# A change to a kernel

A Trainium2 kernel in raw Bass. Each change is traced through the code before it is run; then its result is given, and at the end why.

## The inputs

From the reference program:

~~~python
D_MODEL = 1024
BATCH = 1
SEQ = 256
DEPTH = 4
N_MIXERS = 3
GRID_W = 64
FFN_HIDDEN = -(-8 * D_MODEL // (3 * 256)) * 256
RMS_EPS = 1e-6
LRU_WIDTH = D_MODEL
LRU_HEADS = 8
LRU_BLOCK = LRU_WIDTH // LRU_HEADS
LRU_CONV_W = 4
LRU_C = 8.0
NA_HEADS = 16
NA_HEAD_DIM = D_MODEL // NA_HEADS
NA_WIN_ROWS = 8
NA_WIN_COLS = 16
NEG_INF = -1e30
SC_CONV_W = 3
kernel_name = 'hybrid_lru_natten_shortconv_encoder'
_drawn_inputs = setup_inputs
def setup_inputs(seed: int = 0) -> dict:
    key = jax.random.key(seed)
    ks = jax.random.split(key, 20)
    n_a = (DEPTH + 2) // 3
    n_b = (DEPTH + 1) // 3
    n_c = DEPTH // 3
    f32 = jnp.float32
    def nrm(k, shape, s):
        return jax.random.normal(k, shape, f32) * s
    u = jax.random.uniform(ks[12], (n_a, 2, LRU_WIDTH), f32, 0.9, 0.999)
    p = u ** (1.0 / LRU_C)
    lru_lambda = jnp.log(p) - jnp.log1p(-p)
    return {
        'x': nrm(ks[0], (BATCH, SEQ, D_MODEL), 1.0),
        'c': nrm(ks[1], (BATCH, D_MODEL), 1.0),
        'ada_w': nrm(ks[2], (DEPTH, D_MODEL, 6 * D_MODEL), D_MODEL ** -0.5),
        'ada_b': nrm(ks[3], (DEPTH, 6 * D_MODEL), 0.01),
        'norm_g': 1.0 + nrm(ks[4], (DEPTH, 4, D_MODEL), 0.05),
        'ffn_w_gu': nrm(ks[5], (DEPTH, D_MODEL, 2 * FFN_HIDDEN), D_MODEL ** -0.5),
        'ffn_w_down': nrm(ks[6], (DEPTH, FFN_HIDDEN, D_MODEL), FFN_HIDDEN ** -0.5),
        'lru_w_in': nrm(ks[7], (n_a, D_MODEL, 2 * LRU_WIDTH), D_MODEL ** -0.5),
        'lru_conv_w': nrm(ks[8], (n_a, LRU_CONV_W, LRU_WIDTH), LRU_CONV_W ** -0.5),
        'lru_conv_b': nrm(ks[9], (n_a, LRU_WIDTH), 0.01),
        'lru_gate_w': nrm(ks[10], (n_a, 2, 2, LRU_HEADS, LRU_BLOCK, LRU_BLOCK), LRU_BLOCK ** -0.5),
        'lru_gate_b': nrm(ks[11], (n_a, 2, 2, LRU_WIDTH), 0.01),
        'lru_lambda': lru_lambda,
        'lru_w_out': nrm(ks[13], (n_a, LRU_WIDTH, D_MODEL), LRU_WIDTH ** -0.5),
        'na_w_qkv': nrm(ks[14], (n_b, D_MODEL, 3 * D_MODEL), D_MODEL ** -0.5),
        'na_rpb': nrm(ks[15], (n_b, NA_HEADS, 2 * NA_WIN_ROWS - 1, 2 * NA_WIN_COLS - 1), 0.02),
        'na_w_o': nrm(ks[16], (n_b, D_MODEL, D_MODEL), D_MODEL ** -0.5),
        'sc_w_in': nrm(ks[17], (n_c, D_MODEL, 3 * D_MODEL), D_MODEL ** -0.5),
        'sc_conv_w': nrm(ks[18], (n_c, SC_CONV_W, D_MODEL), SC_CONV_W ** -0.5),
        'sc_w_out': nrm(ks[19], (n_c, D_MODEL, D_MODEL), D_MODEL ** -0.5),
    }
def setup_inputs(seed=0):
    import zlib
    import numpy as np
    out = dict(_drawn_inputs(seed))
    spreads = {}
    factors = {'lru_conv_b': 4.549, 'lru_gate_b': 23.604, 'na_rpb': 8.0}
    for name, (base, spread) in spreads.items():
        noise = np.random.default_rng([zlib.crc32(name.encode()), seed]).standard_normal(out[name].shape)
        drawn = base * np.exp(spread * noise) if base else spread * noise
        out[name] = __import__('jax').numpy.asarray(drawn.astype(out[name].dtype))
    for name, factor in factors.items():
        out[name] = (out[name] * factor).astype(out[name].dtype)
    return out
~~~

## The kernel

This version passes the check below. Parts that the changes do not touch are left out, as marked.

~~~python
import concourse.bass as bass
import numpy as np
from concourse import mybir
from concourse.alu_op_type import AluOpType as ALU
from contextlib import ExitStack
P = 128
D_MODEL, SEQ, DEPTH = 1024, 256, 4
KC = D_MODEL // P
TT = SEQ // P
HALF = 512
FFN_HIDDEN = 2816
FC = FFN_HIDDEN // P
# ... lines 13 to 15 left out
HEADS, HEAD_DIM = 16, 64
GRID_W, ROWS = 64, 4
RPB_ROWS, RPB_COLS = 15, 31
BAND = 6
NEG = -1e30
# ... lines 21 to 31 left out
ADA_HEAD = 2 * D_MODEL // ADA_COLS
def _layout():
    layers, b, q, act, split_norms = [], 0, 0, 0, 0
    for i, kind in enumerate(KINDS):
        mix = dict(b=b, q=q, act=act, split_norms=split_norms, up=MIX_UP[kind], mid=MIX_MID[kind])
        mix["out"] = b + mix["up"] + mix["mid"]
        b, q = mix["out"] + OUT_BLOCKS, q + mix["up"]
        if kind != LRU:
            act, split_norms = act + KC, split_norms + 1
        ffn = dict(b=b, act=act, split_norms=split_norms, up=FC)
# ... lines 42 to 75 left out
def encoder(nc, stream, ada, cols, x_in, norm_g, ada_b, rpb, out):
# ... lines 77 to 79 left out
    with ctx:
        def sb(name, shape, dtype=f32):
            return ctx.enter_context(nc.sbuf_tensor(name, shape, dtype))
        def sem(name):
            return ctx.enter_context(nc.semaphore(name))
        base = -(-nc.sbuf_base // 32) * 32
# ... lines 86 to 90 left out
        at_h_lo, at_act_hi = base + KC * chunk, base + 2 * KC * chunk
# ... lines 92 to 94 left out
        h_plain = over("h_plain", [P, KC, SEQ], base)
        wide = [P, 2, GROUP, SEQ]
        lru_r = [over("lru_r0", wide, at_act_hi + KC * chunk), over("lru_r1", wide, base)]
# ... lines 98 to 101 left out
        bands = [over("band0", [P, HEADS // 2, BAND, GRID_W], at_act_hi + KC * chunk),
                 over("band1", [P, HEADS // 2, BAND, GRID_W], at_act_lo + KC * chunk)]
        probs = over("probs", [P, 4, TT, SEQ], base)
        probs_t = over("probs_t", [P, 4, TT, SEQ], at_h_lo)
        ada_head = [over(f"ada_head{i}", [P, KC, ADA_COLS], base + i * KC * ADA_COLS * 4)
                    for i in range(ADA_HEAD)]
        at_w_hi = base + (2 * KC + 2 * FC) * chunk + SLOTS * BLOCK * 4
# ... lines 109 to 121 left out
        tok = buf_a[:, :].rearrange("p (t d) -> p t d", t=TT)
        feat_a = buf_a[:, :].rearrange("p (k s) -> p k s", k=KC)
        feat_b = buf_b[:, :].rearrange("p (k s) -> p k s", k=KC)
        feat_c = buf_c[:, :].rearrange("p (k s) -> p k s", k=KC)
        lru_a = [buf_a[:, :].rearrange("p (d n s) -> p d n s", d=2, n=GROUP), lru_a1]
        values = buf_c[:, :].rearrange("p (t d) -> p t d", t=TT)
        gate_row = sb("gate_row", [P, D_MODEL])
        bias_row = sb("bias_row", [P, D_MODEL])
        norm_row = sb("norm_row", [P, D_MODEL])
        side = sb("side", [P, SLOTS, SEQ])
        prod = sb("prod", [P, SLOTS, SEQ])
        junk = sb("junk", [P, 4, HALF], bf16)
        col = sb("col", [P, COLS])
        c_act = sb("c_act", [P, KC])
        mod_row = sb("mod_row", [2 * KC, P])
        mod_col = sb("mod_col", [P, 2 * KC])
        scale_col = sb("scale_col", [P, KC])
        lam_n = N_LRU * 2 * KC
        soft = sb("soft", [P, 6, lam_n])
        stat = sb("stat", [P, 24])
        sq_m, sq_x, rs_m, rs_x, part = (stat[:, c:c + n] for c, n in
                                        ((0, 4), (4, 4), (8, TT), (10, TT), (12, TT)))
        minus_half, ones = stat[:, 14:15], stat[:, 15:16]
        smax = sb("smax", [P, 4, TT])
        sneg = sb("sneg", [P, 4, TT])
        ssum = sb("ssum", [P, 4, TT])
        sinv = sb("sinv", [P, 4, TT])
        ident = sb("ident", [P, P])
        up = ctx.enter_context(nc.psum_tensor("up", [P, 4, HALF], f32))
        down = ctx.enter_context(nc.psum_tensor("down", [P, TT, 2, HALF], f32))
        mod_dram = nc.dram_tensor("mod_scratch", [ADA_BLOCKS, ADA_COLS], f32)
        mod_rows = mod_dram.ap().rearrange("a (o c) -> a o c", o=1)
        raw_in = [sem(f"raw_in{s}") for s in range(SLOTS)]
        hi_ready, lo_ready, block_used = sem("hi_ready"), sem("lo_ready"), sem("block_used")
        cols_in, x_loaded = sem("cols_in"), sem("x_loaded")
        ada_in, ada_head_in = sem("ada_in"), [sem(f"ada_head_in{i}") for i in range(ADA_HEAD + 1)]
        ada_early_in = [sem(f"ada_early_in{i}") for i in range(EARLY_SLOTS)]
        head_step, head_ready = sem("head_step"), sem("head_ready")
        acc_step, acc_ready, acc_free = sem("acc_step"), sem("acc_ready"), sem("acc_free")
        mod_out, mod_row_in, rows_in = sem("mod_out"), sem("mod_row_in"), sem("rows_in")
        mod_t_done, mod_col_step, mod_col_ready = sem("mod_t_done"), sem("mod_col_step"), sem("mod_col_ready")
        sum_turn = sem("sum_turn")
        gate_sum_ready, gate_row_ready = sem("gate_sum_ready"), sem("gate_row_ready")
        ident_ready, consts_ready, c_ready = sem("ident_ready"), sem("consts_ready"), sem("c_ready")
        soft_exp, soft_step = sem("soft_exp"), sem("soft_step")
        sq_m_ready, sq_x_ready = sem("sq_m_ready"), sem("sq_x_ready")
        part_ready, rs_m_ready, rs_x_ready = sem("part_ready"), sem("rs_m_ready"), sem("rs_x_ready")
        delta_ready, x_ready, xn_ready, xn_act_ready = (
            sem("delta_ready"), sem("x_ready"), sem("xn_ready"), sem("xn_act_ready"))
        xt_done, h_ready, h_hi_ready, h_lo_even, h_lo_odd = (
            sem("xt_done"), sem("h_ready"), sem("h_hi_ready"), sem("h_lo_even"), sem("h_lo_odd"))
        up_free, down_done = sem("up_free"), sem("down_done")
        side_ready = sem("side_ready")
        prod_ready, act_hi_ready, act_lo_ready = sem("prod_ready"), sem("act_hi_ready"), sem("act_lo_ready")
        conv_ready, conv_step = sem("conv_ready"), sem("conv_step")
# ... lines 177 to 183 stand in the diff
        block = ctx.enter_context(nc.Block())
        def wait(eng, s, value):
            if not isinstance(value, int) or value > 0:
                eng.wait_ge(s, value)
        def each_block(eng, first, n, body):
            b, end = first, first + n
            while b < end and (b % SLOTS or b < SLOTS):
                body(b, b % SLOTS, b // SLOTS)
                b += 1
            rounds = (end - b) // SLOTS
            if rounds > 1:
                with eng.Fori(b // SLOTS, b // SLOTS + rounds) as r:
                    for s in range(SLOTS):
                        body(r * SLOTS + s, s, r)
                b += rounds * SLOTS
            while b < end:
                body(b, b % SLOTS, b // SLOTS)
                b += 1
        def straight(eng, first, n, body):
            for b in range(first, first + n):
                body(b, b % SLOTS, b // SLOTS)
        def quarters():
            for n in range(4):
                yield n, n // 2, n % 2, slice((n % 2) * HALF, (n % 2 + 1) * HALF)
        def norm_bank(v):
            s = first_slot(v)
            banks = [up[:, 3, :], up[:, (s + 1) % SLOTS, :], up[:, (s + 2) % SLOTS, :], down[:, 0, 0, :]]
            return [banks[k // 2][:, (k % 2) * SEQ:(k % 2 + 1) * SEQ] for k in range(KC)]
        def first_slot(v):
            return LAYERS[v // 2][1 + v % 2]["b"] % SLOTS
        @block.sync
        def _(sp):
            lrus = [1]
            def load(m, s):
                if isinstance(m, int) and m >= SLOTS and plain(m - SLOTS):
                    sp.wait_ge(block_used, m - SLOTS + 1)
                elif not isinstance(m, int) or m >= SLOTS:
                    sp.wait_ge(lo_ready, splits(m - SLOTS, lrus[0]))
                sp.dma_start(raw[:, s, :], stream[m]).then_inc(raw_in[s], 16)
            def load_ada(a):
                wait(sp, acc_ready, a - ADA_HEAD)
                sp.dma_start(ada_raw[:, :, :], ada[a]).then_inc(ada_in, 16)
            sp.dma_start(col[:, :], cols).then_inc(cols_in, 16)
            for t in range(TT):
                sp.dma_start(x[:, t, :], x_in[t * P:(t + 1) * P, :]).then_inc(x_loaded, 16)
            for a in range(ADA_HEAD):
                sp.dma_start(ada_head[a][:, :, :], ada[a]).then_inc(ada_head_in[a], 16)
            by_chunk = ada[ADA_HEAD].rearrange("p (k c) -> p k c", k=KC)
            sp.dma_start(ada_raw[:, :, 0:P], by_chunk[:, :, 0:P]).then_inc(ada_head_in[ADA_HEAD], 16)
            for s in range(SLOTS - 1):
                load(s, s)
            sp.dma_start(ada_raw[:, :, P:], by_chunk[:, :, P:]).then_inc(ada_in, 16)
            load(SLOTS - 1, SLOTS - 1)
            def load_early(a):
                i = (a - ADA_HEAD - 1) % EARLY_SLOTS
# ... lines 239 to 277 left out
        def _(pe):
# ... lines 279 to 287 left out
            def first_modulation(columns):
                for j in columns:
                    a, m = divmod(j, ADA_COLS // P)
                    src = ada_head[a] if a < ADA_HEAD else ada_raw
# ... lines 292 to 295 left out
                    for k in range(1 if 0 < a < ADA_HEAD else KC):
                        rhs = ones if 0 < a < ADA_HEAD else c_act[:, k:k + 1]
                        last = nc.tensor.matmul(up[:, first_slot(0), j:j + 1], src[:, k, m * P:(m + 1) * P],
# ... lines 299 to 301 left out
            def transpose_modulation(v):
                pe.wait_ge(mod_row_in, 16 * v)
                nc.tensor.transpose(up[:, first_slot(v), 0:2 * KC], mod_row[:, :], ident[0:2 * KC, 0:2 * KC])\
# ... lines 305 to 317 left out
            def up_phase(norms, b0, n, free, q0):
                def body(b, s, r):
# ... lines 320 to 325 left out
                    for k in range(KC):
                        if first:
                            pe.wait_ge((h_lo_even, h_lo_odd)[k % 2], KC // 2 * norms + k // 2 + 1)
                        for o in range(2):
                            c0 = (2 * k + o) * P
                            last = three(up[:, s, o * SEQ:(o + 1) * SEQ], s, (h_hi, h_lo), k,
# ... lines 332 to 353 left out
            def lru(v, mix, li):
                def loaded(b):
                    pe.wait_ge(raw_in[b % SLOTS], 16 * (b // SLOTS + 1))
                for n in range(KC):
# ... lines 358 to 360 left out
                    for k in range(KC):
                        if n == 0:
                            pe.wait_ge(h_ready, KC * v + k + 1)
                        for o in range(2):
                            c0 = (2 * k + o) * P
                            last = nc.tensor.matmul(up[:, b % SLOTS, o * SEQ:(o + 1) * SEQ],
# ... lines 367 to 401 left out
            def attention(mix):
                def scores(h):
                    p0, n = HEAD_DIM * (h % 2), h // 2
                    if h == 0:
                        pe.wait_ge(up_free, mix["q"] + mix["up"])
                    wait(pe, score_ready, TT * (h - 1))
                    for t in range(TT):
                        last = nc.tensor.matmul(up[:, h % 2, t * SEQ:(t + 1) * SEQ],
# ... lines 410 to 413 left out
                def transpose_probs(h):
                    pe.wait_ge(probs_ready, TT * (h + 1))
                    wait(pe, pt_ready, h - 1)
                    for t in range(TT):
                        for kt in range(TT):
                            last = nc.tensor.transpose(
                                up[:, 2 + h % 2, kt * SEQ + t * P:kt * SEQ + (t + 1) * P],
# ... lines 421 to 433 left out
                pe.wait_ge(v_ready, 4)
                for h in range(HEADS + 3):
                    if h < HEADS:
                        scores(h)
                    if 2 <= h <= HEADS + 1:
# ... lines 439 to 445 left out
            for i, (kind, mix, ffn) in enumerate(LAYERS):
# ... lines 447 to 458 left out
                else:
                    up_phase(mix["split_norms"], mix["b"], mix["up"], up_free, mix["q"])
                if kind == ATTENTION:
                    down_phase((h_hi, h_lo), mix["b"] + mix["up"], mix["mid"], 0, v_done, None)
# ... lines 463 to 467 left out
                up_phase(ffn["split_norms"], ffn["b"], ffn["up"], prod_ready, ffn["prod"])
                down_phase((act_hi, act_lo), ffn["out"], FFN_DOWN, ffn["act"], down_done, act_lo_ready)
        @block.scalar
        def _(act):
# ... lines 472 to 496 left out
            def modulated(v):
                src = norm_bank(v)
                act.wait_ge(mod_col_ready, v + 1)
                for k in range(KC):
                    act.wait_ge(xt_done, KC * v + (k | 1) + 1)
                    dst = h_plain if v % 2 == 0 and LAYERS[v // 2][0] == LRU else feat_b
                    nc.scalar.activation(dst[:, k, :], src[k], ACT.Identity,
                                         scale=scale_col[:, k:k + 1], bias=mod_col[:, k:k + 1])\
                        .then_inc(h_ready, 1)
            def ffn_up(ffn):
                def body(b, s, r):
                    j = b - ffn["b"]
                    act.wait_ge(block_used, b + 1)
                    nc.scalar.activation(side[:, s, :], up[:, s, 0:SEQ], ACT.Silu).then_inc(side_ready, 1)
# ... lines 511 to 513 left out
                each_block(act, ffn["b"], ffn["up"], body)
# ... lines 515 to 518 left out
            def lru(mix, li):
                c0 = COL_LRU + li * LRU_COLS
                def conv(n):
                    b = lru_block(mix, n)
                    s = b % SLOTS
                    act.wait_ge(block_used, b + 1)
                    nc.scalar.activation(feat_c[:, n, :], up[:, s, 0:SEQ], ACT.Gelu_apprx_tanh)
                    nc.scalar.activation(feat_b[:, n, :], up[:, s, SEQ:2 * SEQ], ACT.Identity,
                                         scale=col[:, c0 + 2 * KC + n:c0 + 2 * KC + n + 1],
                                         bias=col[:, c0 + 4 * KC + n:c0 + 4 * KC + n + 1])\
                        .then_inc(conv_ready, 1)
                    round_block(b + SLOTS, s, b // SLOTS + 1)
                def sigmoids(g):
                    b = lru_gates(mix, g)
                    for m in range(2 * GROUP):
                        if m < 2 * GROUP - 1:
                            act.wait_ge(gates_done, (2 * li + g) * (2 * GROUP - 1) + m + 1)
                        else:
                            act.wait_ge(block_used, b + 1)
                        n, d = GROUP * g + m // 2, m % 2
                        bank = down[:, (m % 4) // 2, m % 2, :]
                        for o, dst in ((0, lru_r[g]), (1, lru_i[g])):
                            cb = c0 + (5 + 2 * d + o) * KC + n
                            last = nc.scalar.activation(dst[:, d, m // 2, :], bank[:, o * SEQ:(o + 1) * SEQ],
                                                        ACT.Sigmoid, bias=col[:, cb:cb + 1])
                        last.then_inc(gates_free, 1)
                    round_block(b + SLOTS, b % SLOTS, b // SLOTS + 1)
                def decays(g):
                    act.wait_ge(y_ready, 2 * KC * li + 2 * GROUP * (g + 1))
                    if g == 1:
                        act.wait_ge(w_ready, 4 * li + 2)
                        act.wait_ge(scans_done, 2 * li + 1)
                    for d in range(2):
                        y = lru_r[g][:, d, :, :]
                        nc.scalar.activation(lru_sq[:, d, :, :], y, ACT.Exp, scale=-2.0).then_inc(decay_ready, 1)
                        nc.scalar.activation(lru_a[g][:, d, :, :], y, ACT.Exp, scale=-1.0).then_inc(decay_ready, 1)
                        act.wait_ge(decay_ready, 12 * li + 6 * g + 3 * d + 2)
                        nc.scalar.activation(y, y, ACT.Tanh).then_inc(decay_ready, 1)
                def roots(g):
                    for d in range(2):
                        act.wait_ge(w_ready, 4 * li + 2 * g + d + 1)
                        nc.scalar.activation(lru_r[g][:, d, :, :], lru_r[g][:, d, :, :], ACT.Sqrt)\
                            .then_inc(root_ready, 1)
                for n in range(GROUP):
                    conv(n)
                sigmoids(0)
                decays(0)
                conv(GROUP)
                roots(0)
                for n in range(GROUP + 1, KC):
                    conv(n)
                sigmoids(1)
                decays(1)
                roots(1)
                act.wait_ge(acc_ready, 1 + EARLY)
# ... lines 574 to 594 stand in the diff
                    if n < 3:
                        act.wait_ge(v_done, n + 1)
                    else:
                        act.wait_ge(block_used, mix["out"])
                    nc.scalar.activation(values[:, n // 2, (n % 2) * HALF:(n % 2 + 1) * HALF],
                                         down[:, n // 2, n % 2, :], ACT.Copy).then_inc(v_ready, 1)
                for h in range(HEADS + 4):
                    if h < HEADS:
                        act.wait_ge(neg_ready, h + 1)
                        for t in range(TT):
                            nc.scalar.activation(probs[:, h % 4, t, :], probs[:, h % 4, t, :], ACT.Exp,
                                                 bias=sneg[:, h % 4, t:t + 1],
                                                 accum_out=ssum[:, h % 4, t:t + 1]).then_inc(exp_ready, 1)
                    if 2 <= h <= HEADS + 1:
                        g = h - 2
                        act.wait_ge(pt_done, g + 1)
                        wait(act, pv_done, g - 3)
                        nc.scalar.activation(by_row(probs_t[:, g % 4, :, :].rearrange("p t s -> p (t s)")),
                                             by_row(up[:, 2 + g % 2, :])[:, :, ::-1], ACT.Copy)\
                            .then_inc(pt_ready, 1)
                    if h >= 5 and h % 2 == 1:
                        n = (h - 5) // 2
                        act.wait_ge(pv_done, 2 * n + 2)
                        nc.scalar.activation(act_hi[:, n, :], down[:, (n % 4) // 2, n % 2, 0:SEQ],
                                             ACT.Copy).then_inc(act_hi_ready, 1)
            def short_conv(mix):
                def pair(b, s, r):
                    n = b - mix["b"]
                    act.wait_ge(block_used, b + 1)
                    nc.scalar.activation(side[:, s, :], up[:, s, SEQ:2 * SEQ], ACT.Copy).then_inc(side_ready, 1)
                    round_block(b + SLOTS, s, r + 1)
                    act.wait_ge(up_free, mix["q"] + n + 1)
                    nc.scalar.activation(feat_c[:, n, :], feat_b[:, n, :], ACT.Copy,
                                         scale=col[:, COL_SC + KC + n:COL_SC + KC + n + 1]).then_inc(conv_ready, 1)
                straight(act, mix["b"], KC, pair)
                def gate(b, s, r):
                    j = b - mix["b"] - KC
                    round_block(b + SLOTS, s, r + 1)
                    act.wait_ge(up_free, mix["q"] + KC + j + 1)
                    for n in (2 * j, 2 * j + 1):
                        nc.scalar.activation(act_hi[:, n, :], feat_a[:, n, :], ACT.Copy).then_inc(act_hi_ready, 1)
                straight(act, mix["b"] + KC, mix["up"] - KC, gate)
            act.wait_ge(cols_in, 16)
            nc.scalar.activation(c_act[:, :], col[:, COL_C:COL_C + KC], ACT.Silu).then_inc(c_ready, 1)
            act.wait_ge(soft_step, 1)
            nc.scalar.activation(soft[:, 1, :], soft[:, 0, :], ACT.Exp, scale=-1.0).then_inc(soft_exp, 1)
            normed_x(0)
            modulated(0)
            li = 0
            for i, (kind, mix, ffn) in enumerate(LAYERS):
                if kind == LRU:
                    lru(mix, li)
                    li += 1
                elif kind == ATTENTION:
                    attention(mix)
# ... lines 650 to 664 left out
        def _(dve):
# ... lines 666 to 678 left out
            def ada_block(a):
                src = ada_raw
                if isinstance(a, int) and a == ADA_HEAD:
                    dve.wait_ge(ada_in, 16)
                elif isinstance(a, int) and a <= ADA_HEAD + EARLY:
                    turn, i = divmod(a - ADA_HEAD - 1, EARLY_SLOTS)
                    dve.wait_ge(ada_early_in[i], 16 * (turn + 1))
                    src = ada_early[i]
# ... lines 687 to 689 left out
                nc.vector.tensor_scalar(ada_acc[:, :], src[:, 0, :], c_act[:, 0:1], None, ALU.mult)\
                    .then_inc(acc_step, 1)
                for k in range(1, KC):
                    dve.wait_ge(acc_step, a * (KC - 1) + (k - ADA_HEAD * (KC - 1)))
                    last = nc.vector.scalar_tensor_tensor(ada_acc[:, :], src[:, k, :], c_act[:, k:k + 1],
# ... lines 695 to 719 left out
            def modulation(v):
                i, part = divmod(v, 2)
                dve.wait_ge(mod_t_done, v + 1)
                cb = COL_ADA_B + (6 * i + 3 * part) * KC
                nc.vector.tensor_tensor(mod_col[:, :], up[:, first_slot(v), 0:2 * KC],
# ... lines 725 to 758 left out
            def ffn_up(ffn):
                def body(b, s, r):
# ... lines 761 to 764 left out
                    nc.vector.tensor_tensor(prod[:, s, :], side[:, s, :], up[:, s, SEQ:2 * SEQ], ALU.mult)\
                        .then_inc(prod_ready, 1)
                    prepare(b, s, r)
                straight(dve, ffn["b"], SLOTS, body)
                each_block(dve, ffn["b"] + SLOTS, ffn["up"] - SLOTS, body)
            def lru(mix, li):
# ... lines 771 to 773 left out
                def conv(n):
                    b = lru_block(mix, n)
                    s = b % SLOTS
                    src = up[:, s, SEQ:2 * SEQ]
                    dve.wait_ge(conv_ready, mix["conv"] + n + 1)
                    for m, (k, d) in enumerate(((0, 2), (1, 1), (3, -1))):
# ... lines 780 to 782 left out
                        last = nc.vector.scalar_tensor_tensor(
                            feat_b[:, n, lo:hi], src[:, lo - d:hi - d], tap(k, n), feat_b[:, n, lo:hi],
# ... lines 785 to 789 left out
                        dve.wait_ge(gates_free, 2 * KC * li + 2 * n + d + 1)
                        cs = (li * 2 + d) * KC + n
                        nc.vector.tensor_scalar(lru_r[g][:, d, m // 2, :], lru_r[g][:, d, m // 2, :],
                                                soft[:, 5, cs:cs + 1], None, ALU.mult).then_inc(y_ready, 1)
                def weights(g):
                    for d in range(2):
                        dve.wait_ge(decay_ready, 12 * li + 6 * g + 3 * d + 3)
                        nc.vector.scalar_tensor_tensor(lru_r[g][:, d, :, :], lru_sq[:, d, :, :], 1.0,
                                                       lru_r[g][:, d, :, :], ALU.add, ALU.mult).then_inc(w_ready, 1)
                def scans(g):
                    for d in range(2):
                        dve.wait_ge(root_ready, 4 * li + 2 * g + d + 1)
                        dve.wait_ge(ix_ready, 2 * KC * li + 2 * GROUP * (g + 1))
                        link(nc.vector.tensor_tensor(lru_r[g][:, d, :, :], lru_r[g][:, d, :, :],
                                                     lru_i[g][:, d, :, :], ALU.mult), 1)
                        step = 1 if d == 0 else -1
                        for m in range(GROUP):
                            last = nc.vector.tensor_tensor_scan(lru_i[g][:, d, m, ::step], lru_a[g][:, d, m, ::step],
                                                                lru_r[g][:, d, m, ::step], 0.0, ALU.mult, ALU.add)
                    last.then_inc(scans_done, 1)
                def mixed(g):
                    dve.wait_ge(scans_done, 2 * li + g + 1)
                    link(nc.vector.tensor_tensor(lru_i[g][:, 0, :, :], lru_i[g][:, 0, :, :], lru_i[g][:, 1, :, :],
                                                 ALU.add), 1)
                    for m in range(GROUP):
                        n = GROUP * g + m
                        nc.vector.tensor_tensor(feat_b[:, n, :], lru_i[g][:, 0, m, :], feat_c[:, n, :], ALU.mult)\
                            .then_inc(prod_ready, 1)
                for n in range(GROUP):
                    conv(n)
                    if n > 0:
                        ada_behind(lru_block(mix, n - 1))
                decay_exponents(0)
                ada_behind(lru_block(mix, GROUP - 1))
                weights(0)
                conv(GROUP)
                ada_behind(lru_gates(mix, 0))
                for n in range(GROUP + 1, KC - 1):
                    conv(n)
                    ada_behind(lru_block(mix, n - 1))
                conv(KC - 1)
                scans(0)
                mixed(0)
                decay_exponents(1)
                ada_behind(lru_block(mix, KC - 2))
                weights(1)
                scans(1)
                mixed(1)
                ada_behind(lru_block(mix, KC - 1))
                ada_behind(lru_gates(mix, 1))
            def attention(mix):
                def body(b, s, r):
                    n = b - mix["b"]
                    dve.wait_ge(q_ready, n + 1)
                    nc.vector.tensor_copy(feat_b[:, n, :], up[:, s, SEQ:2 * SEQ]).then_inc(up_free, 1)
# ... lines 845 to 854 stand in the diff
                            j0 = (2 - 2 * t) * GRID_W
                            nc.vector.tensor_tensor_reduce(
                                out=probs[:, h % 4, t, :], in0=up[:, h % 2, t * SEQ:(t + 1) * SEQ],
                                in1=band[:, j0:j0 + SEQ], scale=1.0, scalar=-3e38, op0=ALU.add, op1=ALU.max,
                                accum_out=smax[:, h % 4, t:t + 1]).then_inc(score_ready, 1)
                        dve.wait_ge(score_ready, TT * (h + 1))
                        nc.vector.tensor_scalar(sneg[:, h % 4, :], smax[:, h % 4, :], -1.0, None, ALU.mult)\
                            .then_inc(neg_ready, 1)
                    if 1 <= h <= HEADS:
                        g = h - 1
                        dve.wait_ge(exp_ready, TT * (g + 1))
                        nc.vector.reciprocal(sinv[:, g % 4, :], ssum[:, g % 4, :]).then_inc(inv_ready, 1)
                        dve.wait_ge(inv_ready, g + 1)
                        for t in range(TT):
                            nc.vector.tensor_scalar(probs[:, g % 4, t, :], probs[:, g % 4, t, :],
                                                    sinv[:, g % 4, t:t + 1], None, ALU.mult)\
                                .then_inc(probs_ready, 1)
                    if h >= 5 and h % 2 == 1:
                        n = (h - 5) // 2
                        dve.wait_ge(act_hi_ready, mix["act"] + n + 1)
                        nc.vector.tensor_tensor(act_lo[:, n, :], down[:, (n % 4) // 2, n % 2, 0:SEQ],
                                                act_hi[:, n, :].bitcast(f32), ALU.subtract).then_inc(act_lo_ready, 1)
            def short_conv(mix):
                def pair(b, s, r):
                    n = b - mix["b"]
                    dve.wait_ge(side_ready, mix["side"] + n + 1)
                    nc.vector.tensor_tensor(feat_b[:, n, :], up[:, s, 0:SEQ], side[:, s, :], ALU.mult)\
                        .then_inc(up_free, 1)
                    prepare(b, s, r)
                    dve.wait_ge(conv_ready, mix["conv"] + n + 1)
                    for k, d in ((0, 1), (2, -1)):
                        lo, hi = max(d, 0), SEQ + min(d, 0)
                        w = col[:, COL_SC + k * KC + n:COL_SC + k * KC + n + 1]
                        link(nc.vector.scalar_tensor_tensor(
                            feat_c[:, n, lo:hi], feat_b[:, n, lo - d:hi - d], w, feat_c[:, n, lo:hi],
                            ALU.mult, ALU.add), 1)
                straight(dve, mix["b"], KC, pair)
                def gate(b, s, r):
                    j = b - mix["b"] - KC
                    dve.wait_ge(block_used, b + 1)
                    two = slice(2 * j * SEQ, (2 * j + 2) * SEQ)
                    nc.vector.tensor_tensor(buf_a[:, two], up[:, s, :], buf_c[:, two], ALU.mult)\
                        .then_inc(up_free, 1)
                    prepare(b, s, r)
                straight(dve, mix["b"] + KC, mix["up"] - KC, gate)
            dve.wait_ge(cols_in, 16)
            lam = [soft[:, n, :] for n in range(6)]
            for li in range(N_LRU):
                c0 = COL_LRU + li * LRU_COLS + 9 * KC
                lam_col = col[:, c0:c0 + 2 * KC]
                last = nc.vector.scalar_tensor_tensor(lam[0][:, li * 2 * KC:(li + 1) * 2 * KC], lam_col, -1.0,
                                                      lam_col, ALU.mult, ALU.max)
            link(last)
            normed_x(0)
            for li in range(N_LRU):
# ... lines 910 to 939 left out
            for i, (kind, mix, ffn) in enumerate(LAYERS):
# ... lines 941 to 948 left out
                straight(dve, mix["out"], OUT_BLOCKS - 2, prepare)
# ... lines 950 to 953 left out
                straight(dve, ffn["end"] - SLOTS, SLOTS - 2, prepare)
                boundary(2 * i + 1, ffn["end"])
        @block.gpsimd
        def _(pool):
            def inverse_rms(sums, arrived, count, t, dst, ready):
                pool.wait_ge(arrived, count - 1)
                nc.gpsimd.tensor_scalar(part[:, t:t + 1], sums[:, 2 * t:2 * t + 1], EPS, None, ALU.add)\
# ... lines 961 to 964 left out
                nc.gpsimd.tensor_tensor(part[:, t:t + 1], part[:, t:t + 1], sums[:, 2 * t + 1:2 * t + 2], ALU.add)\
# ... lines 966 to 968 left out
                nc.gpsimd.tensor_tensor(dst[:, t:t + 1], part[:, t:t + 1], minus_half, ALU.pow).then_inc(ready, 1)
            parts = [0]
            def sum_ada(a):
# ... lines 972 to 974 left out
                nc.gpsimd.partition_all_reduce(ada_sum[:, :], ada_acc[:, :], P, bass.bass_isa.ReduceOp.add)\
# ... lines 976 to 978 left out
            def mod_at(i, group, rows):
                off = (6 * i + group) * D_MODEL
                return off, -(-(off + rows * P) // ADA_COLS)
            def load_mod_row(v):
                i, part = divmod(v, 2)
                off, n = mod_at(i, 3 * part, 2 * KC)
                pool.wait_ge(mod_out, 16 * (n - ADA_HEAD))
                wait(pool, mod_t_done, v)
                pool.dma_start(mod_row[:, :], bass.AP(mod_dram, off, [[P, 2 * KC], [1, P]]))\
                    .then_inc(mod_row_in, 16)
            def load_gate_row(u):
                i, part = divmod(u, 2)
                group = 3 * part + 2
                off, n = mod_at(i, group, KC)
# ... lines 993 to 995 left out
                pool.dma_start(gate_row[:, :], bass.AP(mod_dram, off, every)).then_inc(rows_in, 16)
                pool.dma_start(bias_row[:, :], bass.AP(ada_b.tensor, (6 * i + group) * D_MODEL, every))\
                    .then_inc(rows_in, 16)
                pool.dma_start(norm_row[:, :], bass.AP(norm_g.tensor, (4 * i + 2 * part + 1) * D_MODEL, every))\
                    .then_inc(rows_in, 16)
            def make_gate_row(u):
                pool.wait_ge(rows_in, 48 * (u + 1))
                nc.gpsimd.tensor_tensor(gate_row[:, :], gate_row[:, :], bias_row[:, :], ALU.add)\
                    .then_inc(gate_sum_ready, 1)
                pool.wait_ge(gate_sum_ready, u + 1)
                nc.gpsimd.tensor_tensor(gate_row[:, :], gate_row[:, :], norm_row[:, :], ALU.mult)\
                    .then_inc(gate_row_ready, 1)
            def behind(b, s, r):
                if isinstance(b, int):
                    if b in row_work:
                        step, u = row_work[b]
                        step(u)
                    if ada_after(b) is not None:
                        sum_ada(ada_after(b))
                elif s == SLOTS - 1 and ada_in_loop[0]:
                    sum_ada(r + 11)
            ada_in_loop = [True]
            row_work = {}
            for i, (kind, mix, ffn) in enumerate(LAYERS):
                row_work[mix["b"] + 3] = (load_gate_row, 2 * i)
                row_work[mix["out"] - 1 if kind == LRU else mix["b"] + 7] = (make_gate_row, 2 * i)
            def norms(u, v):
                if u is not None:
                    for t in range(TT):
                        inverse_rms(sq_m, sq_m_ready, 4 * u + 2 * t + 2, t, rs_m, rs_m_ready)
                if v is not None:
                    for t in range(TT):
                        inverse_rms(sq_x, sq_x_ready, 4 * v + 2 * t + 2, t, rs_x, rs_x_ready)
                    for k in range(1, KC, 2) if v % 2 or LAYERS[v // 2][0] != LRU else ():
                        pool.wait_ge(h_hi_ready, KC * LAYERS[v // 2][1 + v % 2]["split_norms"] + k + 1)
                        nc.gpsimd.tensor_tensor(h_lo[:, k, :], feat_b[:, k, :], h_hi[:, k, :].bitcast(f32),
                                                ALU.subtract).then_inc(h_lo_odd, 1)
            def act_low(n, src, base):
                pool.wait_ge(act_hi_ready, n + (base + 1))
                nc.gpsimd.tensor_tensor(act_lo[:, n, :], src, act_hi[:, n, :].bitcast(f32), ALU.subtract)\
                    .then_inc(act_lo_ready, 1)
            def out_phase(u, first, n):
                end = first + n
                if u + 1 < 2 * DEPTH:
                    load_mod_row(u + 1)
                if n > OUT_BLOCKS:
                    load_gate_row(u)
                    each_block(pool, first, n - OUT_BLOCKS, behind)
                    make_gate_row(u)
                straight(pool, end - OUT_BLOCKS, OUT_BLOCKS - 2, behind)
                norms(u, u + 1 if u + 1 < 2 * DEPTH else None)
                straight(pool, end - 2, 2, behind)
            def lru(mix, li):
                b0 = mix["b"]
                for g in range(2):
                    for b in range(b0, b0 + GROUP - 1) if g == 0 else range(lru_gates(mix, 0), lru_block(mix, KC - 2)):
                        behind(b, b % SLOTS, b // SLOTS)
                    for m in range(2 * GROUP):
                        n, d = GROUP * g + m // 2, m % 2
                        pool.wait_ge(gates_free, 2 * KC * li + 2 * n + d + 1)
                        nc.gpsimd.tensor_tensor(lru_i[g][:, d, m // 2, :], lru_i[g][:, d, m // 2, :],
                                                feat_b[:, n, :], ALU.mult).then_inc(ix_ready, 1)
# ... lines 1058 to 1078 stand in the diff
                    j = b - mix["b"] - KC
                    for n in (2 * j, 2 * j + 1):
                        act_low(n, feat_a[:, n, :], mix["act"])
                    behind(b, s, r)
                straight(pool, mix["b"] + KC, mix["up"] - KC, gate)
            def ffn_up(ffn):
                def body(b, s, r):
                    act_low(b - ffn["b"], prod[:, s, :], ffn["act"])
                    behind(b, s, r)
                each_block(pool, ffn["b"], ffn["up"], body)
            nc.gpsimd.memset(minus_half, -0.5).then_inc(consts_ready, 1)
            nc.gpsimd.memset(ones, 1.0).then_inc(consts_ready, 1)
            nc.gpsimd.memset(ident[:, :], 0.0).then_inc(ident_ready, 1)
            pool.wait_ge(ident_ready, 1)
            nc.gpsimd.affine_select(out=ident[:, :], in_=ident[:, :], compare_op=ALU.not_equal, fill=1.0,
                                    base=0, pattern=[[-1, P]], channel_multiplier=1).then_inc(ident_ready, 1)
            pool.wait_ge(consts_ready, 2)
            norms(None, 0)
            sum_ada(ADA_HEAD)
            li = 0
            for i, (kind, mix, ffn) in enumerate(LAYERS):
                if kind == LRU:
                    lru(mix, li)
                    li += 1
                elif kind == ATTENTION:
                    attention(mix)
                else:
                    short_conv(mix)
                out_phase(2 * i, mix["out"], OUT_BLOCKS)
                ada_in_loop[0] = ada_after(ffn["end"] - 1 - (ffn["end"] % SLOTS)) is not None
                ffn_up(ffn)
                out_phase(2 * i + 1, ffn["out"], FFN_DOWN)
def _counts():
    side = prod = conv = 0
    for kind, mix, ffn in LAYERS:
        mix.update(side=side, prod=prod, conv=conv)
        if kind == SHORT_CONV:
            side += KC
        if kind == LRU:
            prod += KC
        if kind != ATTENTION:
            conv += KC
        ffn.update(side=side, prod=prod)
        side += FC
        prod += FC
_counts()
def _up_blocks(wa, wb):
    n = wa.shape[1] // P
    both = np.stack([w.reshape(KC, P, n, P) for w in (wa, wb)])
    return both.transpose(3, 2, 1, 0, 4).reshape(n, P, BLOCK)
def _down_blocks(w):
    return w.reshape(-1, 2, P, D_MODEL).transpose(0, 2, 1, 3).reshape(-1, P, BLOCK)
def _columns(v):
    return np.ascontiguousarray(v.reshape(-1, P).T)
def kernel(x, c, ada_w, ada_b, norm_g, ffn_w_gu, ffn_w_down,
           lru_w_in, lru_conv_w, lru_conv_b, lru_gate_w, lru_gate_b, lru_lambda, lru_w_out,
# ... lines 1135 to 1186 left out
~~~

## The check

Each version is built for the chip and then run in the instruction-level simulator with its race detector on. The run must end, and the outputs must be finite and agree with the reference within bounds. A version can fail by a data race, a semaphore race, a deadlock, NaN or inf, wrong values, a read of memory that it has not written, or a refusal by the build. The simulator fills memory that was never written with NaN and refuses most reads of bytes that still belong to an earlier tile. The race detector takes semaphore waits and drains, with what follows from them, as order. Queue order serves between TensorE's matmuls and transposes, except in the row-tile case below; on another engine it does not order a compute instruction's write after an earlier compute instruction's read, whatever the distance. It also counts as data races, when nothing orders them, two engines on one PSUM bank and 32-partition quadrant, reads included; two matmuls from different row tiles of one tiling mode into one bank and quadrant; and two Pool instructions in which different Q7 cores both read or both write the same 16 partitions, the cores being counted from each operand's start partition. A wait on an engine's compute instruction covers its earlier compute instructions. Most reads of SBUF or PSUM bytes last written under another tensor's name are refused, padding included.

## Change 1, to the kernel above

~~~diff
--- before.py
+++ after.py
@@ -177,7 +177,8 @@
         gates_done, gates_free, y_ready, ix_ready = sem("gates_done"), sem("gates_free"), sem("y_ready"), sem("ix_ready")
         scans_done = sem("scans_done")
         decay_ready, w_ready, root_ready, vector_step = sem("decay_ready"), sem("w_ready"), sem("root_ready"), sem("vector_step")
-        q_ready, v_done, v_ready, band_in, band_ready = sem("q_ready"), sem("v_done"), sem("v_ready"), sem("band_in"), sem("band_ready")
+        q_ready, v_done, v_ready, band_ready = sem("q_ready"), sem("v_done"), sem("v_ready"), sem("band_ready")
+        band_in = [sem(f"band_in{half}") for half in range(2)]
         scores_done, score_ready, neg_ready, exp_ready = sem("scores_done"), sem("score_ready"), sem("neg_ready"), sem("exp_ready")
         inv_ready, probs_ready, pt_done, pt_ready, pv_done = sem("inv_ready"), sem("probs_ready"), sem("pt_done"), sem("pt_ready"), sem("pv_done")
         stored = sem("stored")
@@ -574,21 +575,20 @@
             def by_row(v):
                 return v.rearrange("p (r c) -> p r c", c=GRID_W)
             def attention(mix):
-                for half in range(2):
-                    for rl in range(2):
-                        for j in range(BAND):
-                            row = half * HEADS // 2 * RPB_ROWS + j + 5 - rl
-                            off = row * RPB_COLS + RPB_COLS // 2 - (GRID_W - 1)
-                            src = bass.AP(rpb.tensor, off, [[1, GRID_W], [RPB_ROWS * RPB_COLS, HEADS // 2],
-                                                            [1, GRID_W]])
-                            act.dma_start(bands[half][rl * GRID_W:(rl + 1) * GRID_W, :, j, :], src)\
-                                .then_inc(band_in, 16)
+                def load_band(half, rl, j):
+                    row = half * HEADS // 2 * RPB_ROWS + j + 5 - rl
+                    off = row * RPB_COLS + RPB_COLS // 2 - (GRID_W - 1)
+                    src = bass.AP(rpb.tensor, off, [[1, GRID_W], [RPB_ROWS * RPB_COLS, HEADS // 2], [1, GRID_W]])
+                    act.dma_start(bands[half][rl * GRID_W:(rl + 1) * GRID_W, :, j, :], src)\
+                        .then_inc(band_in[half], 16)
                 def body(b, s, r):
                     n = b - mix["b"]
                     act.wait_ge(block_used, b + 1)
                     nc.scalar.activation(by_row(feat_a[:, n, :])[:, :, ::-1], by_row(up[:, s, 0:SEQ]), ACT.Copy,
                                          scale=HEAD_DIM ** -0.5).then_inc(q_ready, 1)
                     round_block(b + SLOTS, s, r + 1)
+                    for band in range(3 * n, 3 * n + 3):
+                        load_band(band // (2 * BAND), band // BAND % 2, band % BAND)
                 straight(act, mix["b"], mix["up"], body)
                 down_rounds(mix["b"] + mix["up"], mix["mid"])
                 for n in range(4):
@@ -845,10 +845,11 @@
                     prepare(b, s, r)
                 straight(dve, mix["b"], mix["up"], body)
                 straight(dve, mix["b"] + mix["up"], mix["mid"], prepare)
-                dve.wait_ge(band_ready, 8)
                 for h in range(HEADS + 4):
                     if h < HEADS:
                         dve.wait_ge(scores_done, h + 1)
+                        if h % 8 == 0:
+                            dve.wait_ge(band_ready, 4 * (h // 8 + 1))
                         wait(dve, pt_done, h - 3)
                         band = bands[h // 8][:, h % 8, :, :].rearrange("p j c -> p (j c)")
                         for t in range(TT):
@@ -1058,21 +1059,26 @@
                     for b in (lru_block(mix, GROUP - 1),) if g == 0 else range(lru_block(mix, KC - 2), mix["out"]):
                         behind(b, b % SLOTS, b // SLOTS)
             def attention(mix):
-                pool.wait_ge(band_in, 16 * 4 * BAND)
-                for half in range(2):
-                    for rl in range(2):
-                        part = bands[half][rl * GRID_W:(rl + 1) * GRID_W, :, :, :].rearrange("p h j c -> p (h j) c")
-                        rows = HEADS // 2 * BAND
-                        low, high = part[:, :, 0:48], part[:, :, 16:GRID_W]
-                        nc.gpsimd.affine_select(out=low, in_=low, compare_op=ALU.is_ge, fill=NEG, base=8 - (GRID_W - 1),
-                                                pattern=[[0, rows], [1, 48]], channel_multiplier=1)\
-                            .then_inc(band_ready, 1)
-                        pool.wait_ge(band_ready, 4 * half + 2 * rl + 1)
-                        nc.gpsimd.affine_select(out=high, in_=high, compare_op=ALU.is_ge, fill=NEG, base=GRID_W - 1 + 7 - 16,
-                                                pattern=[[0, rows], [-1, 48]], channel_multiplier=-1)\
-                            .then_inc(band_ready, 1)
-                pool.wait_ge(band_ready, 8)
-                straight(pool, mix["b"], mix["up"] + mix["mid"], behind)
+                def mask(half, rl):
+                    pool.wait_ge(band_in[half], 16 * 2 * BAND)
+                    part = bands[half][rl * GRID_W:(rl + 1) * GRID_W, :, :, :].rearrange("p h j c -> p (h j) c")
+                    rows = HEADS // 2 * BAND
+                    low, high = part[:, :, 0:48], part[:, :, 16:GRID_W]
+                    nc.gpsimd.affine_select(out=low, in_=low, compare_op=ALU.is_ge, fill=NEG, base=8 - (GRID_W - 1),
+                                            pattern=[[0, rows], [1, 48]], channel_multiplier=1)\
+                        .then_inc(band_ready, 1)
+                    pool.wait_ge(band_ready, 4 * half + 2 * rl + 1)
+                    nc.gpsimd.affine_select(out=high, in_=high, compare_op=ALU.is_ge, fill=NEG, base=GRID_W - 1 + 7 - 16,
+                                            pattern=[[0, rows], [-1, 48]], channel_multiplier=-1)\
+                        .then_inc(band_ready, 1)
+                    pool.wait_ge(band_ready, 4 * half + 2 * rl + 2)
+                straight(pool, mix["b"], mix["up"], behind)
+                for rl in range(2):
+                    mask(0, rl)
+                    straight(pool, mix["b"] + mix["up"] + rl, 1, behind)
+                straight(pool, mix["b"] + mix["up"] + 2, mix["mid"] - 2, behind)
+                for rl in range(2):
+                    mask(1, rl)
             def short_conv(mix):
                 straight(pool, mix["b"], KC, behind)
                 def gate(b, s, r):
~~~

### Trace

1. Hunks in order.
 - Semaphores: `band_in` becomes two, one per half.
 - Scalar `attention`: the 24 band DMAs leave the head of the function and go to the end of each `body` trip, three per trip, on `band_in[half]`.
 - Vector `attention`: `wait_ge(band_ready, 8)` before the head loop becomes a wait for 4 at h = 0 and for 8 at h = 8.
 - Pool `attention`: the mask code becomes `mask(half, rl)`. It now runs after the up blocks, between the mid blocks and after them, where it used to run before everything. The closing wait goes inside `mask`.
 - Buffers touched: `band0`, `band1`. No PSUM bank and no new space.

2. Does every band still get loaded exactly once? The new lines are `for band in range(3 * n, 3 * n + 3)` and `load_band(band // (2 * BAND), band // BAND % 2, band % BAND)` with BAND = 6.
 - n = 0 gives bands 0, 1, 2, so (0,0,0), (0,0,1), (0,0,2).
 - n = 3 gives 9, 10, 11, so (0,1,3) to (0,1,5).
 - n = 4 gives 12, 13, 14, so (1,0,0) to (1,0,2).
 - n = 7 gives 21, 22, 23, so (1,1,3) to (1,1,5).

 With eight trips that is 2 × 2 × 6 = 24 with no repeats. `MIX_UP` is left out, but `body` writes `feat_a[:, n, :]`, which has KC = 8 chunks, and one block carries one 128-column chunk of queries beside one of keys. Eight trips therefore follow from the shapes. The formulas for `row`, `off` and `src` are unchanged, so the values and the DRAM bounds are too.

3. The counts on `band_in[half]`: 12 DMAs per half at 16 each is 192, and `pool.wait_ge(band_in[half], 16 * 2 * BAND)` waits for 16 × 12 = 192. Could the wait be met by a mixture while one DMA is still in flight? The total equals the threshold, so every increment is needed. The Trainium skill's DMA page warns that two DMAs sharing one semaphore can meet a partial count; here only the full count is awaited. A shared semaphore with a threshold of 192 would have let half 1 fill in for half 0, and the split into two names removes that. Attention occurs once (DEPTH = 4, `n_b` = (4+1)//3 = 1), so no second round needs an offset.

4. `band_ready` counts. mask(0,0): low makes 1, wait for 1, high makes 2, wait for 2. mask(0,1): low 3, wait 4·0+2·1+1 = 3, high 4, wait 4. mask(1,0): 5, 6. mask(1,1): 7, wait 7, 8, wait 8. Each increment is awaited before the next is issued, so no count can be met by a different instruction. Low covers columns 0 to 47 and high 16 to 63; the overlap is ordered by the inner wait.

5. Vector reads: `band = bands[h // 8][...]`. At h = 0 the wait is for 4, which is both partition halves of `band0`. Trips h = 1 to 7 read the same tensor. At h = 8 the wait is for 8, which is `band1`; h = 15 is still `band1`. The trips h = 16 to 19 do not enter the branch. Each wait stands before the `tensor_tensor_reduce`, so no unmasked or unloaded bytes are read.

6. Does the later DMA hit a live use of the region? `band0` lies at `at_act_hi + KC * chunk` and takes 8 × 6 × 64 × 4 = 12288 bytes, 12 chunks of 1024 bytes, against 22 − 8 = 14 free chunks of `act_hi`; `band1` stands the same way in `act_lo`. Earlier users are the `ada_head` tiles and layer 0's LRU tiles and FFN. The scalar queue issues these DMAs only after layer 0's normalisation, and now also after `act.wait_ge(block_used, b + 1)`, which a matmul of the attention layer reaches after the FFN's down matmuls. That is later than before, and nothing is advanced.

 During the up phase the printed writers include `feat_a`, `feat_b`, the raw slots and the split weights. `probs` starts at `base` and takes 4 × 2 × 256 × 4 = 8192 bytes, eight chunks, so it ends at `at_h_lo`; `probs_t` then ends at `at_act_hi`. The attention mixer writes `act_hi` and `act_lo` only at n < 8, below the bands. The placement of `ada_early` is left out; the scalar engine's `act.wait_ge(acc_ready, 1 + EARLY)` in the LRU closes its use before this layer.

7. Pool against Pool: is `mask` now beside instructions it used to precede? `behind` runs `sum_ada` and the gate-row work, which touch `ada_acc`, `ada_sum`, `gate_row` and their kin, not the bands. An `affine_select` from partition 64 can use different cores from a 128-partition `act_low` over the same bytes. The earlier `act_low` writes of layer 0 reach PE through `act_lo_ready` and come back by `band_in`; the later ones, in this layer's FFN, follow `pool.wait_ge(band_ready, 4 * half + 2 * rl + 2)`. The GPSIMD page asks for such a wait where a Pool instruction reads partitions that a different core wrote in the preceding one.

8. What went with the removed early Pool wait on `band_in`? It ordered `behind(mix["b"] + 3)`, which reloads `gate_row`, after scalar work. Lines 993 to 995 of `load_gate_row` are left out. By then Pool has passed `norms(1, 2)`: its waits on `sq_x_ready` and `h_hi_ready` follow the boundary that consumed the previous gate row. The reload does not hang on the removed wait as far as the printed lines show.

9. Block order in Pool: up blocks b to b+7, mask(0,0), b+8, mask(0,1), b+9, then b+10 and b+11, mask(1,0), mask(1,1). With mid = 4 (1024 rows over 256 per block) each `behind` still runs once, in order.

10. Can this deadlock? mask(0,·) needs scalar trips 0 to 3, which need PE and Vector for those blocks; Vector's `prepare` may need Pool's sums, and Pool has by then run `behind` for all eight up blocks. Vector at h = 0 has finished every mid `prepare`, so Pool's remaining `behind` calls have their sums, and mask(1,·) needs only DMAs issued by trip 7. At h = 8 Vector waits on a Pool that waits on nothing later. Scalar's DMAs precede its attention loop. No cycle appears.

11. Legality: the `affine_select` operands, the DMA shapes and the partition starts 0 and 64 are those of the removed code, and one more semaphore is added.

12. Weighing: the riskiest new access is Vector's read of `band1` at h = 8 while Pool masks it during the first heads. `if h % 8 == 0: dve.wait_ge(band_ready, 4 * (h // 8 + 1))` closes it. The remaining doubt is in the unseen lines of the gate-row load and `sum_ada`. The forecast is that it should pass.

Verdict before the run: it passes the check (chance of passing: 90 in 100).

### Result

The version passed the check.

## Why change 1 passed

A near version failed with a data race:

~~~text
RaceCondition: Serialization hazard (Pool instruction with Q7 core 0 reading SBUF partitions 64-79 then Pool instruction with Q7 core 4 reading SBUF partitions 64-79): the earlier instruction is Pool instruction #182 and engine Pool is only synchronized with Pool instructions through #181 when the current instruction issues; two Q7 cores both reading, or both writing, the same 16 SBUF partitions at the same time can corrupt data and hang the Pool engine (seen on trn2 hardware). Make the Pool engine wait for the earlier instruction's completion before it issues the current one.
Earlier instruction:
[cut]
~~~

From that version to this one:

~~~diff
--- before.py
+++ after.py
@@ -1072,4 +1072,5 @@
                                             pattern=[[0, rows], [-1, 48]], channel_multiplier=-1)\
                         .then_inc(band_ready, 1)
+                    pool.wait_ge(band_ready, 4 * half + 2 * rl + 2)
                 straight(pool, mix["b"], mix["up"], behind)
                 for rl in range(2):
@@ -1079,5 +1080,4 @@
                 for rl in range(2):
                     mask(1, rl)
-                pool.wait_ge(band_ready, 8)
             def short_conv(mix):
                 straight(pool, mix["b"], KC, behind)
~~~

The weakest place is Pool's new order, with the masks now interleaved with `behind`. `mask(0, 1)` works on `bands[half][rl * GRID_W:(rl + 1) * GRID_W, ...]`, whose start partition is 64. Cores are counted from that start, so core 0 serves partitions 64-79. Next comes `straight(pool, mix["b"] + mix["up"] + rl, 1, behind)`, where `behind` may call `sum_ada`. Its `partition_all_reduce` runs over `P` = 128 partitions from 0, so core 4 serves 64-79.

`pool.wait_ge(band_ready, 4 * half + 2 * rl + 2)`, here a wait for 4, makes Pool wait for the second `affine_select` first.

The near version lacked that line. After `mask(0, 1)` its next printed wait on `band_ready` was inside `mask(1, 0)`, and its last was `pool.wait_ge(band_ready, 8)`. Its message has core 0 and then core 4 reading 64-79, with Pool synchronized only through #181. The pair is likely the second select of `mask(0, 1)` (#182) and `sum_ada`'s reduce; the message does not name them.

The deciding rule, from the message and the check, concerns the 16 partitions whichever bytes are read. The GPSIMD page supplies the ground: consecutive Pool instructions are no barrier between cores. In the kernel before the change, all masks ran together and a wait for 8 preceded every `behind` of this mixer.

On a chip. No chip run of this version is shown, and a pass in the simulator leaves that open.

The trace in hindsight. The forecast was right. Step 7 decided it by citing the wait inside `mask`, but for too narrow a reason. It set `behind` aside because its work touches "not the bands", and put the core hazard "over the same bytes". The hazard needs no shared bytes, only different cores both reading or both writing the same 16 partitions, so a reduce in the `behind` calls after `mask(0, 1)` was the nearer danger, not the later `act_low`. Step 12 accordingly ranked Vector's read of `band1` as riskiest; the near run points to the Pool pair. The other counts hold: 24 loads, 192 per half, eight `band_ready` steps.

Step 8 rested on the left-out lines of `load_gate_row`. The pass settles this doubt for the simulator only.

To carry over. When Pool work starting at partition 64 is moved between Pool instructions over 128 partitions, look for a completion wait at each such change of start partition, even where the two touch different tensors.
